# A change to a kernel

A Trainium2 kernel in raw Bass. Each change is traced through the code before it is run; then its result is given, and at the end why.

## The inputs

From the reference program:

~~~python
D_MODEL = 1024
BATCH = 1
SEQ = 512
DEPTH = 1
D_MIX = D_MODEL
GLA_HEADS = 4
GLA_DV = D_MIX // 2 // GLA_HEADS
GLA_DK = GLA_DV // 2
GLA_LOWRANK = 16
GLA_TAU = 16.0
GLA_CHUNK = 64
SWA_HEADS = 8
SWA_KV_HEADS = 2
SWA_HD = (D_MIX - GLA_HEADS * GLA_DV) // SWA_HEADS
SWA_WINDOW = 128
D_FF = 2816
CONV_K = 3
EPS = 1e-6
GLA_Q = GLA_HEADS * GLA_DK
GLA_K = GLA_HEADS * GLA_DK
GLA_V = GLA_HEADS * GLA_DV
GLA_R = GLA_HEADS * GLA_DV
SWA_Q = SWA_HEADS * SWA_HD
SWA_K = SWA_KV_HEADS * SWA_HD
SWA_V = SWA_KV_HEADS * SWA_HD
SPLITS = (GLA_Q, GLA_K, GLA_V, GLA_R, GLA_LOWRANK, SWA_Q, SWA_K, SWA_V)
P_IN = sum(SPLITS)
DEPTH_2 = 2
HEAD_DIM = 64
FOX_HEADS = 8
NSA_HEADS = 8
NSA_KV_GROUPS = 2
NSA_GROUP_SIZE = NSA_HEADS // NSA_KV_GROUPS
CMP_BLOCK = 32
CMP_STRIDE = 16
SLC_BLOCK = 64
N_SELECT = 16
WINDOW = 512
Q_BLOCK = 128
POOL_WINDOWS = (2, 4, 8, 16)
POOL_GROUP = D_MODEL // len(POOL_WINDOWS)
FFN_HIDDEN = -(-8 * D_MODEL // (3 * 256)) * 256
RMS_EPS = 1e-6
BIG = 1e30
def setup_inputs(seed=0):
    out = dict(first_inputs(seed))
    for name, value in second_inputs(seed + 1).items():
        if name != "x":
            out[name + "_2"] = value
    return out
def setup_inputs(seed=0):
    import zlib
    import numpy as np
    out = dict(_drawn_inputs(seed))
    spreads = {}
    factors = {'b_alpha': 2.935,
     'gla_norm': 5.276,
     'q_norm': 8.0,
     'k_norm': 8.0,
     'sinks': 33.816,
     'ffn_norm': 3.578,
     'conv_b': 3.412,
     'nsa_cmp_pe_2': 6.157,
     'pool_scale_2': 3.695}
    for name, (base, spread) in spreads.items():
        noise = np.random.default_rng([zlib.crc32(name.encode()), seed]).standard_normal(out[name].shape)
        drawn = base * np.exp(spread * noise) if base else spread * noise
        out[name] = __import__('jax').numpy.asarray(drawn.astype(out[name].dtype))
    for name, factor in factors.items():
        out[name] = (out[name] * factor).astype(out[name].dtype)
    return out
~~~

## The kernel

This version passes the check below. Parts that the changes do not touch are left out, as marked.

~~~python
import numpy as np
import concourse.bass as bass
from concourse import mybir
from contextlib import ExitStack
P = 128
S = 512
D = 1024
KD = D // P
FF = 2816
KF = FF // P
WU = 8
EPS = 1e-6
# ... lines 13 to 22 left out
RAW, SPL = 4, 2
PHASES = [("in_a", 19), ("out_a", 8), ("up_a", 44), ("down_a", 22), ("in_b", 23), ("out_b", 8),
          ("up_b0", 44), ("down_b0", 22), ("pool", 2), ("up_b1", 44), ("down_b1", 22)]
FIRST, COUNT, ORDER = {}, {}, [p[0] for p in PHASES]
_n = 0
for _name, _c in PHASES:
    FIRST[_name], COUNT[_name] = _n, _c
# ... lines 30 to 37 left out
def raw_loaded(n):
    return 16 * sum(LOADS[n % RAW:n + 1:RAW])
# ... lines 40 to 77 left out
def build(nc, xT, vecs, conv, sinks, w_alpha2, pe, cmp_w1, cmp_w2, weights, yT, flow=FLOW):
# ... lines 79 to 84 left out
    with ctx:
# ... lines 86 to 89 left out
        raw = [sb(f"raw{i}", [P, WU * P]) for i in range(RAW)]
# ... lines 91 to 199 left out
        raw_ready = [sem(f"raw_ready{i}") for i in range(RAW)]
        hi_done, lo_done, unit_done = sem("hi_done"), sem("lo_done"), sem("unit_done")
# ... lines 202 to 286 left out
        def raw_of(n):
            return raw[n % RAW][:, :].rearrange("p (k c) -> p k c", c=S // 2) if n == POOL_1 else raw[n % RAW][:, :]
        def whigh(n):
            if n == 2:
                return oh[:, 0:WU * P]
            if n == POOL_1:
                return map_pieces(alo, 8)
            if n in KEPT:
                return hhi[:, KEPT[n] * WU * P:KEPT[n] * WU * P + WU * P]
            return ahi[:, (16 + 2 * EXTRA[n]) * S:(18 + 2 * EXTRA[n]) * S] if n in EXTRA else whi[n % SPL][:, :]
        def wlow(n):
            if n == 2:
                return ol[:, 0:WU * P]
            if n == POOL_1:
                return map_pieces(alo, 12)
            if n in KEPT:
                return hlo[:, KEPT[n] * WU * P:KEPT[n] * WU * P + WU * P]
            return alo[:, (16 + 2 * EXTRA[n]) * S:(18 + 2 * EXTRA[n]) * S] if n in EXTRA else wlo[n % SPL][:, :]
# ... lines 305 to 443 left out
        def _(sp):
# ... lines 445 to 450 left out
            def head_pair(t, n):
                first, c = SOURCE["q"] + 2 * (t % 2), HD * (t // 2)
                sp.dma_start(raw[n % RAW][:, :].rearrange("p (j a c) -> p j a c", a=2, c=HD),
                             weights["in_b"][first:first + 2, :, :].rearrange("a p (j c) -> p j a c", c=P)
                             [:, :, :, c:c + HD]).then_inc(raw_ready[n % RAW], 16)
            def source(p, u):
                return SOURCE[UNITS_B[u]] if p == "in_b" else SOURCE_A[UNITS_A[u]] if p == "in_a" else u
            for p in names:
                n0 = FIRST[p]
                def load(u, i, p=p, n0=n0):
                    n = n0 + u
                    if n >= RAW:
                        sp.wait_ge(lo_done, n - RAW + 1 + 4 * i)
                    if p == "in_b" and UNITS_B[u][0] == "q":
                        head_pair(int(UNITS_B[u][1]), n)
                    else:
                        for first, end, t, c in pieces(p, source(p, u)):
                            sp.dma_start(raw[n % RAW][:, first * P:end * P],
                                         weights[p][bass.ds(t + 4 * i, 1), :, c * P:(c + end - first) * P]
                                         .rearrange("a p c -> (a p) c")).then_inc(raw_ready[n % RAW], 16)
# ... lines 471 to 489 left out
        def _(pool):
# ... lines 491 to 517 left out
            fill(select(distA[:, :], [[-1, 2 * P]], P, 1, ALU.is_ge, BIG))
            select(distA[:, :], [[1, 2 * P]], -1, -1, ALU.is_ge, BIG).then_inc(const_a, 1)
            if "in_a" in names:
                for k in range(1, len(PAIRS_A) + 1):
                    w = P * min(PAIRS_A[k - 1][1] + 1, 2)
                    pool.wait_ge(A["rec"], k)
                    for s in (2 * k - 2, 2 * k - 1):
                        part = pA[:, s % 6, 2 * P - w:2 * P]
                        pool.tensor_scalar(part, part, fcA[:, s:s + 1], invc[:, 0:1], ALU.mult, ALU.mult
                                           ).then_inc(A["scaled"], 1)
            if has_b:
                pool.wait_ge(unit_done, mix_unit + 1)
                for half in range(2):
                    rows = slice(HD * half, HD * half + HD)
                    for kv in range(2):
                        pool.dma_start(cw1[rows, kv, :].rearrange("p (l h) -> p l h", h=HD),
                                       cmp_w1[kv].rearrange("d (l a h) -> d a l h", a=2, h=HD)[:, half]).then_inc(ld_cmp, 16)
                        pool.dma_start(cw2[rows, kv * HD:kv * HD + HD], cmp_w2[kv]).then_inc(ld_cmp, 16)
                        pool.dma_start(cpe[rows, kv * 32:kv * 32 + 32], pe[kv]).then_inc(ld_cmp, 16)
                for buf in (kca[:, :, :], kcb[:, :, :], vcs[:, :, :, :], csr[:, :]):
                    fill(pool.memset(buf.bitcast(f32), 0.0))
                fill(pool.memset(gluv[:, :, :, :], 0.0))
                fill(pool.memset(triang[:, :], 0.0))
                fill(select(triang[:, :], [[-1, P]], 0, 1, ALU.is_ge, -1e32))
                fill(pool.iota(distB[:, :], [[8, S]], -8 * (S - P), -8, allow_small_or_imprecise_dtypes=True))
                fill(select(distB[:, :], [[-1, S]], S - P, 1, ALU.is_ge, -8 * BIG))
                dc = distC[:, :].rearrange("p (b n) -> p b n", n=32)
                pat = [[P, NB], [-16, 32]]
                fill(pool.iota(dc, pat, -31, 1, allow_small_or_imprecise_dtypes=True))
                fill(select(dc, pat, -31, 1, ALU.is_ge, BIG))
                fill(pool.memset(dc[:, :, NCMP:32], BIG))
                fill(pool.memset(seen[:, :], 1.0))
                select(seen[:, :], [[0, 32]], -31, 1, ALU.is_ge, 0.0).then_inc(const_b, 1)
                def over_keys(v):
                    return v.rearrange("p (g n) -> p g n", n=1).broadcast_to([P, 8, 32])
                pg = pc[:, :, :].rearrange("p h (b n) -> p (h b) n", n=32)
                pool.wait_ge(B["gate"], 3)
                for k in range(STEPS_B):
                    for s in (2 * k - 2, 2 * k - 1) if 0 <= k - 1 < NPAIR else []:
                        kind, t, hh, b = item(s)
                        w = P * (b + 1)
                        pool.wait_ge(B["fac"], k)
                        if kind == "fox":
                            pool.tensor_scalar(ptile(s)[:, 0:w], ptile(s)[:, 0:w], fcB[:, s:s + 1], invc[:, 0:1],
                                               ALU.mult, ALU.mult).then_inc(B["scaled"], 1)
                        else:
                            c = HD * b + 32 + 3 * (2 * t + hh) + (1 if kind == "slc" else 2)
                            pool.tensor_scalar(ptile(s)[:, 0:w], ptile(s)[:, 0:w], fcB[:, s:s + 1], gates[:, c:c + 1],
                                               ALU.mult, ALU.mult).then_inc(B["scaled"], 1)
                    for t in range(4):
                        if k == nsa_at(t) + 1:
                            pool.wait_ge(B["cmp"], 5 * t + 1)
                            pool.tensor_tensor(pg, pg, over_keys(cst[:, 0:8]), ALU.subtract).then_inc(B["cmp_pool"], 1)
                        if k == nsa_at(t) + 3:
                            pool.wait_ge(B["cmp"], 5 * t + 5)
                            pool.tensor_tensor(pg, pg, over_keys(cst[:, 8:16]), ALU.mult).then_inc(B["cmp_pool"], 1)
                    for u in finished_at("in_b", k - 1) if k else []:
                        n = mix_unit + u + 2
                        pool.wait_ge(hi_done, n + 1)
                        pool.wait_ge(lo_done, n)
                        pool.tensor_tensor(wlo[n % SPL][:, :], raw[n % RAW][:, :], whi[n % SPL][:, :].bitcast(f32),
                                           ALU.subtract).then_inc(lo_done, 1)
            def lower(e):
                base = H_BASE[e]
                for m in range(KD):
                    pool.wait_ge(h_hi, base + m + 1)
                    pool.wait_ge(hx_ready, 8 * RAMP.index(e) + m + 1)
                    pool.tensor_tensor(tile(hlo, m), hx[:, m % 2, :], tile(hhi, m).bitcast(f32), ALU.subtract
                                       ).then_inc(h_lo, 1)
            if "up_b0" in names:
                lower(4)
            if "pool" in names:
                pool.wait_ge(unit_done, FIRST["down_b0"] + 1)
                for g in range(NPOOL):
                    w = 2 << g
                    pair = band[:, 2 * g:2 * g + 2, :]
                    fill(pool.memset(pair, 1.0 / w))
                    fill(pool.tensor_copy(band[:, 2 * g + 1, 0:w - 1], invc[:, 0:w - 1]))
                    fill(select(pair, [[0, 2], [-1, P + MAXW]], w - 1, 1, ALU.is_ge, 0.0))
                fill(select(band[:, :, :], [[0, 2 * NPOOL], [1, P + MAXW]], 0, -1, ALU.is_ge, 0.0))
# ... lines 598 to 603 stand in the diff
                for half in range(2):
                    for m in ON_POOL:
                        pool.wait_ge(last_scaled, KD * half + m + 1)
                        pool.tensor_tensor(half_tile(x, m, half), half_tile(x, m, half), half_tile(mt, m, half), ALU.add
                                           ).then_inc(last_added, 1)
        @block.scalar
        def _(act):
            def split_hi(n, i):
                act.wait_ge(raw_ready[n % RAW], raw_loaded(n) + 16 * i)
                if n in EXTRA:
                    act.wait_ge(unit_done, n - EXTRA[n] - 7 if n < FIRST["pool"] else FIRST["pool"])
                elif n in KEPT:
                    act.wait_ge(unit_done, KEPT_AFTER[n])
                elif n in END_LAST:
                    act.wait_ge(unit_done, END_LAST[n])
                elif n == POOL_0:
                    act.wait_ge(unit_done, FIRST["down_b0"] + END_UNIT + 1)
                elif n == POOL_1:
                    act.wait_ge(half_done, HALF_BASE["down_b0"] + 2)
                elif EXTRA.get(n - AHEAD, SPL) < SPL:
                    act.wait_ge(unit_done, n - AHEAD - EXTRA[n - AHEAD])
                elif n > SPL:
                    act.wait_ge(unit_done, n - SPL + 1 + 4 * i)
                act.activation(whigh(n), raw_of(n), ACT.Copy).then_inc(hi_done, 1)
            def evacuate(p, u, i):
                n = FIRST[p] + u
                if p[:2] == "in":
                    return
                if p[:2] == "up":
                    if u % 2:
                        hidden(p, u, i)
                elif p[:4] == "down":
                    if u in DOWN_END:
                        m = DOWN_END[u]
                        if m in DOWN_INNER:
                            act.wait_ge(down_done, DOWN_BASE[p] + DOWN_INNER.index(m) + 1)
                        else:
                            act.wait_ge(unit_done, n + 1)
                        normalized(p, m, m % 4, None)
                elif p[:3] == "out":
                    act.wait_ge(unit_done, n + 1)
                    normalized(p, u, out_bank(p, u), None)
            def normalized(p, m, bank, scale):
                if p in XMODE:
                    act.wait_ge(evac[p], m + 1)
                if m >= 2:
                    act.wait_ge(sq_used, sq_base[p] + m - 1)
                src = tile(x, m) if p in XMODE else ps[:, bank, :]
                scale = 1.0 if scale is None else scale
                if p in XMODE:
                    act.activation(tile(hhi, m), tile(x, m), ACT.Copy, scale=col(GAIN[NEXT[p]], m)).then_inc(h_hi, 1)
                act.activation(sq[:, m % 2, :], src, ACT.Square, scale=scale).then_inc(sq_ready, 1)
                if p not in XMODE and not (p == "pool" and m < DVE_COPIES):
                    act.activation(tile(mt, m), ps[:, bank, :], ACT.Copy).then_inc(evac[p], 1)
            def hidden(p, u, i):
                k, f, fi = hid, u // 2, 2 * i
                done = pair_base[p] + f + fi
                if f >= 1 or p != "up_a":
                    act.wait_ge(k["prod"], done)
                if p == "up_a":
                    for s in range(2):
                        c = f + s * KF
                        act.wait_ge(evac[p], u + s + 4 * i)
                        act.activation(cvt[:, s, :], pre[:, s, :], ACT.Identity,
                                       bias=convw[:, bass.ds(3 * 2 * KF + c + fi, 1)],
                                       scale=convw[:, bass.ds(2 * 2 * KF + c + fi, 1)]).then_inc(k["tap2"], 1)
                    act.wait_ge(k["tap0"], 2 * f + 1 + 2 * fi)
                    act.activation(sil[:, :], cvt[:, 0, :], ACT.Silu).then_inc(k["silu"], 1)
                else:
                    act.wait_ge(evac[p], u + 4 * i)
                    act.activation(sil[:, :], pre[:, 0, :], ACT.Silu).then_inc(k["silu"], 1)
                act.wait_ge(k["prod"], done + 1)
                act.activation(tile(ahi, f + fi), gated[:, :], ACT.Copy).then_inc(k["ahi"], 1)
            def gemm(p):
                n0, count = FIRST[p], ALONE.get(p, COUNT[p])
                if p[:2] == "up":
                    act.preload_act_table(ACT.Silu)
                if p[:4] == "down":
                    act.preload_act_table_set(LN_EXP)
                def step(u, i):
# ... lines 684 to 1063 left out
        def _(dve):
            def split_lo(n, i):
                dve.wait_ge(hi_done, n + 1 + 4 * i)
                dve.tensor_tensor(wlow(n), raw_of(n), whigh(n).bitcast(f32),
                                  ALU.subtract).then_inc(lo_done, 1)
# ... lines 1069 to 1131 left out
            def hidden(p, u, i):
# ... lines 1133 to 1144 left out
                if p == "up_a" and u == COUNT[p] - 1:
                    split_lo(FIRST[p] + u + 2, 0)
# ... lines 1147 to 1169 left out
                dve.tensor_tensor(tile(alo, f + fi), gated[:, :], tile(ahi, f + fi).bitcast(f32),
                                  ALU.subtract).then_inc(k["alo"], 1)
            def gemm(p):
# ... lines 1173 to 1175 left out
                def step(u, i):
                    split_lo(n0 + u, i)
# ... lines 1178 to 1181 left out
                if n0 in EXTRA:
                    split_lo(n0 + AHEAD + 1, 0)
# ... lines 1184 to 1189 left out
                if p in IN_HALVES:
                    units(dve, first, END_UNIT + 3, count, step)
                    for u in range(END_UNIT + 3, COUNT[p]):
                        split_lo(n0 + u, 0)
# ... lines 1194 to 1197 left out
                for k in range(2):
                    if k == 0 and n0 + count in EXTRA:
                        split_lo(n0 + count, 0)
# ... lines 1201 to 1203 left out
                    if n0 + count in EXTRA:
                        for n in range(n0 + count + 1, n0 + count + AHEAD) if k == 0 else [n0 + count + AHEAD]:
                            split_lo(n, 0)
                    elif n0 + count + k < n_units:
                        split_lo(n0 + count + k, 0)
            def clear_sum(p):
                e = next(e for e, q in STREAMED.items() if q == p)
                dve.memset(sumsq[:, :], 0.0).then_inc(zeroed, 1)
                dve.wait_ge(zeroed, sorted(STREAMED).index(e) + 1)
            def beside(p, u):
                evacuate(p, u, 0)
                n = FIRST[p] + u + 2
                if n < n_units:
                    split_lo(n, 0)
            def norm(e):
                if e == 0:
                    dve.wait_ge(ld_gain, 16)
                    for m in range(KD):
                        lower(e, H_BASE[e], m)
                    split_lo(1, 0)
                    split_lo(2, 0)
                    for m in range(1, KD):
                        squares_added(e, m)
            def squares_added(e, m):
                k = SUMMED.index(e)
                dve.wait_ge(ramp_sq, 8 * k + m + 1)
                if m >= 2:
                    dve.wait_ge(ramp_sum, 7 * k + m - 1)
                dve.tensor_tensor(sumsq[:, :] if m == KD - 1 else ps[:, BANK_MS, :], sq[:, m % 2, :],
                                  ps[:, BANK_MS, :], ALU.add).then_inc(ramp_sum, 1)
            def lower(e, base, m):
                dve.wait_ge(h_hi, base + m + 1)
                dve.scalar_tensor_tensor(out=tile(hlo, m), in0=tile(x, m), scalar=col(GAIN[e], m),
                                         in1=tile(hhi, m).bitcast(f32), op0=ALU.mult, op1=ALU.subtract
                                         ).then_inc(h_lo, 1)
            def post(e):
                if e == LAST:
                    return
                dve.wait_ge(rstd_ready, e + 1)
                ramp(e)
            def half_summed(p, m, half):
                q, cols = m + 2 * half, HALVES[half]
                dve.wait_ge(sq_ready, sq_base[p] + q + 1)
                dve.wait_ge(sq_used, sq_base[p] + q)
                dve.tensor_tensor(sumsq[:, cols], sumsq[:, cols], sq[:, q % 2, cols], ALU.add).then_inc(sq_used, 1)
            def handover():
                p = "down_b0"
                def half_lower(m, half):
                    dve.wait_ge(h_hi, H_BASE[6] + KD * half + m + 1)
                    dve.scalar_tensor_tensor(out=half_tile(alo, m, half), in0=half_tile(x, m, half), scalar=col(GAIN[6], m),
                                             in1=half_tile(ahi, m, half).bitcast(f32), op0=ALU.mult, op1=ALU.subtract
                                             ).then_inc(h_lo, 1)
                def half_post(m, half):
                    y = half_tile(mt, m, half)
                    dve.scalar_tensor_tensor(out=y, in0=y, scalar=col(GAIN[5], m), in1=rstd[:, HALVES[half]],
                                             op0=ALU.mult, op1=ALU.mult).then_inc(post_done, 1)
                    if m >= 1:
                        half_lower(m - 1, half)
                    dve.wait_ge(post_done, X_BASE[5] + KD * half + m + 1)
                    dve.tensor_tensor(half_tile(x, m, half), half_tile(x, m, half), y, ALU.add).then_inc(x_done, 1)
                half_summed(p, 6, 0)
                def squares_added_up(i):
                    dve.wait_ge(bsq_ready, 2 * i + 2)
                    if i >= 2:
                        dve.wait_ge(squares_sum, i - 1)
                    dve.tensor_tensor(square_pair(0), square_pair(0), square_pair(i), ALU.add).then_inc(squares_sum, 1)
                half_summed(p, 7, 0)
                dve.wait_ge(rstd_ready, 6)
                dve.wait_ge(evac[p], KD)
                for m in range(KD):
                    half_post(m, 0)
                    if m == 1:
                        split_lo(POOL_0, 0)
                    if m == 4:
                        squares_added_up(1)
                        half_summed(p, 6, 1)
                    if m == 6:
                        squares_added_up(2)
                half_summed(p, 7, 1)
                half_lower(KD - 1, 0)
                squares_added_up(3)
                split_lo(POOL_1, 0)
                dve.wait_ge(rstd_ready, 7)
                dve.wait_ge(evac[p], KD + 2)
# ... lines 1288 to 1293 stand in the diff
                clear_sum("pool")
            def z_out(half, g):
                dve.wait_ge(*map_done(half, g))
                for b in range(2 * half + ACT_Z[half, g], 2 * half + 2):
                    dve.tensor_scalar(zt[:, b, g * GW:g * GW + GW],
                                      ps[:, Z_BANK[g][half], (b % 2) * GW:(b % 2) * GW + GW],
                                      rcol[:, b:b + 1], None, ALU.mult).then_inc(B["zc_dve"], 1)
            def ramp(e):
                base = X_BASE[e]
                for m in range(KD):
                    out = ps[:, BANKS_T[m % 2], :]
                    if m >= 2:
                        dve.wait_ge(x_done, base + m - 1)
                    dve.scalar_tensor_tensor(out=out, in0=tile(mt, m),
                                             scalar=gscale[:, m:m + 1] if e == 7 else col(GAIN[e], m),
                                             in1=ps[:, BANK_RSTD, :], op0=ALU.mult, op1=ALU.mult).then_inc(post_done, 1)
                    dve.wait_ge(post_done, base + m + 1)
                    dve.tensor_tensor(tile(x, m), tile(x, m), out, ALU.add).then_inc(x_done, 1)
                    if m >= 3:
                        squares_added(e + 1, m - 2)
                squares_added(e + 1, KD - 2)
                squares_added(e + 1, KD - 1)
            def ending(p):
                for half in range(2):
                    for m in END_ROWS:
                        half_summed(p, m, half)
                    last_post(half)
            def last_post(half):
                dve.wait_ge(rstd_ready, LAST + half + 1)
                dve.wait_ge(evac[ENDING], END_ROWS[0] + 2 * half + 2)
                for m in range(KD):
                    k = ON_DVE.index(m) if m in ON_DVE else None
                    done = len(ON_DVE) * half + (k or 0)
                    if k is not None and done >= 2:
                        dve.wait_ge(last_sum, done - 1)
                    out = half_tile(mt, m, half) if k is None else ps[:, BANKS_T[done % 2], HALVES[half]]
                    dve.scalar_tensor_tensor(out=out, in0=half_tile(mt, m, half), scalar=col(GAIN[LAST], m),
                                             in1=ps[:, BANK_RSTD, HALVES[half]], op0=ALU.mult, op1=ALU.mult
                                             ).then_inc(last_scaled, 1)
                    if k is not None:
                        dve.wait_ge(last_scaled, KD * half + m + 1)
                        dve.tensor_tensor(half_tile(x, m, half), half_tile(x, m, half), out, ALU.add).then_inc(last_sum, 1)
            def mix_a():
                p = "in_a"
                def normed(i):
                    name = NORMS[i]
                    out = tile(za, ZGV + name) if i >= 5 else arow(name)
                    gain = "gla_norm" if i >= 5 else "k_norm" if i == 0 else "q_norm"
                    dve.wait_ge(A["nrstd"], i + 1)
                    if i >= 5:
                        dve.wait_ge(A["oc"], name + 1)
                    else:
                        dve.wait_ge(evac[p], UNIT_A[name] + 1)
                    dve.scalar_tensor_tensor(out=out, in0=out, scalar=col(gain), in1=rst2[:, i % 2, :],
                                             op0=ALU.mult, op1=ALU.mult).then_inc(A["nq"], 1)
                gk, gq = za[:, ZGK * S:ZGK * S + 2 * S], za[:, ZGQ * S:ZGQ * S + 2 * S]
                dve.wait_ge(ld_vec, 48)
                for t in range(2):
                    dve.wait_ge(A["logit"], t + 1)
                    dve.tensor_scalar(tile(la, t), ps[:, 6 + t, :], col("b_alpha", t), None, ALU.add
                                      ).then_inc(A["logit_b"], 1)
                beside(p, 6)
                normed(0)
                normed(1)
                dve.wait_ge(A["lsig"], 3)
                dve.scalar_tensor_tensor(out=la[:, :], in0=la[:, :], scalar=0.0, in1=eb[:, :], op0=ALU.min,
                                         op1=ALU.subtract).then_inc(A["decay"], 1)
                dve.wait_ge(A["decay"], 1)
                for t in range(2):
                    dve.tensor_tensor_scan(tile(cum, t), segm[:, :], tile(la, t), 0.0, ALU.mult, ALU.add
                                           ).then_inc(A["decay"], 1)
                    beside(p, 7 + t)
                dve.wait_ge(A["decay"], 3)
                for t in range(2):
                    cv = tile(cum, t).rearrange("p (n c) -> p n c", c=CHUNK)
                    ev = tile(kd, t).rearrange("p (n c) -> p n c", c=CHUNK)
                    dve.tensor_tensor(ev, cv[:, :, CHUNK - 1:CHUNK].broadcast_to([P, NCH, CHUNK]), cv,
                                      ALU.subtract).then_inc(A["rest"], 1)
                dve.wait_ge(A["bias"], NHEADS)
                dve.tensor_scalar(biasA[:, :, 2 * P:2 * P + 1], sink[:, :].rearrange("p (h a) -> p h a", a=1), 8.0, None,
# ... lines 1374 to 1390 left out
                for k in range(STEPS_A):
# ... lines 1392 to 1427 left out
                    if k >= 6 and k % 4 == 2:
                        t = k // 4 - 1
                        dve.wait_ge(A["ohi"], t + 1)
                        dve.tensor_tensor(tile(ol, 4 + t), ps[:, 4, :], tile(oh, 4 + t).bitcast(f32), ALU.subtract
                                          ).then_inc(A["olo"], 1)
                    for u in ended(p, k):
                        n = FIRST[p] + u + 2
                        split_lo(n, 0)
                for u in finished_at(p, STEPS_A - 1):
                    beside(p, u)
                for h in range(5):
# ... lines 1439 to 1443 left out
                    if h:
                        dve.wait_ge(A["ohi"], 4 + h)
                        dve.tensor_tensor(tile(ol, h - 1), tile(za, ZGV + h - 1), tile(oh, h - 1).bitcast(f32), ALU.subtract
                                          ).then_inc(A["olo"], 1)
            def mix_b():
                p = "in_b"
                def convert(i):
# ... lines 1451 to 1453 left out
                    dve.scalar_tensor_tensor(out=dst[other, :], in0=zrow(name)[own, :], scalar=conv_scale(name, h),
                                             in1=dst[own, :].bitcast(f32), op0=ALU.mult, op1=ALU.subtract
                                             ).then_inc(B["conv_lo"], 1)
                def values(j, bank, out):
                    v = out.rearrange("p b h c -> p (b h) c")
                    dve.wait_ge(B["v_hi"], j + 1)
                    return dve.tensor_tensor(v[:, :, HD:P], ps[:, bank, :].rearrange("p (a d) -> p a d", d=HD),
                                             v[:, :, 0:HD].bitcast(f32), ALU.subtract)
# ... lines 1462 to 1470 left out
                dve.scalar_tensor_tensor(out=pB[0:8, 0, :], in0=pB[0:8, 0, :], scalar=0.0, in1=pB[0:8, 1, :],
                                         op0=ALU.min, op1=ALU.subtract).then_inc(B["forget"], 1)
# ... lines 1473 to 1487 left out
                dve.tensor_tensor(csr[32:40, :], pB[0:8, 2, :], csr[0:8, :].bitcast(f32), ALU.subtract
                                  ).then_inc(B["forget"], 1)
                evacuate(p, 9, 0)
                for g in range(2):
                    own, other = halves(g)
                    dve.wait_ge(B["cm_hi"], 2 * g + 2)
                    for dst, rows in ((kca, other), (kcb, own)):
                        dve.tensor_tensor(dst[rows, g, 0:NCMP], ps[own, 4, 0:NCMP], kca[own, g, 0:NCMP].bitcast(f32),
                                          ALU.subtract).then_inc(B["cm_lo"], 1)
# ... lines 1497 to 1499 left out
                for k in range(STEPS_B):
# ... lines 1501 to 1507 left out
                            w = P * (b + 1)
                            if kind == "fox":
                                dve.wait_ge(B["misc_free"], MISC_NO["nc", t, hh] + 1)
                                bias, scale = ncb[:, hh, 0:w], -0.125
                            else:
                                bias, scale = distB[:, S - w:S], -0.125 * SLOPE[2 * t + hh]
                            dve.wait_ge(B["s"], s + 1)
                            if s >= 6:
                                dve.wait_ge(B["t"], s - 5)
                            dve.tensor_tensor_reduce(out=ptile(s)[:, 0:w], in0=ps[:, s % 2, 0:w], in1=bias,
                                                     scale=scale, scalar=3e38, op0=ALU.add, op1=ALU.min,
                                                     accum_out=nmB[:, s:s + 1]).then_inc(B["m"], 1)
                    if k == 0:
                        for b in range(NB):
                            r = slice(32 * b, 32 * b + 32)
                            dve.wait_ge(B["cm_hi"], 4 + b + 1)
                            dve.tensor_tensor(vcs[r, b, :, HD:P], ps[r, 2:4, 0:HD],
                                              vcs[r, b, :, 0:HD].bitcast(f32), ALU.subtract).then_inc(B["cm_lo"], 1)
                        split_lo(FIRST[p] + 11, 0)
                    if 0 <= k - 2 < NPAIR:
                        j = k - 2
                        for s in (2 * j, 2 * j + 1):
                            n = item(s)[3] + 1
                            dve.wait_ge(B["hi"], s + 1)
                            dve.tensor_tensor(ptl[:, j % 2, 0:n, s % 2, :],
                                              ps[:, 2 + s % 2, 0:n * P].rearrange("p (j q) -> p j q", q=P),
                                              pth[:, j % 2, 0:n, s % 2, :].bitcast(f32), ALU.subtract
                                              ).then_inc(B["lo"], 1)
                    for o, (last, kind, t, c) in enumerate(FILLS):
                        if last + 4 == k:
                            dve.wait_ge(B["half"], o + 1)
                            part, rest = ps[0:HD, 4 + o % 2, :], sq[0:HD, o % 2, :]
                            if kind == "fox":
                                dve.tensor_tensor(outf[HD * c:HD * c + HD, t * S:t * S + S], part, rest, ALU.add
                                                  ).then_inc(B["on"], 1)
                            for hh in range(2) if kind == "nsa" else []:
                                q, r = (4 + (2 * t + hh) % 4) * S + 2 * P * c, HD * (t // 2)
                                part4, rest4 = [v.rearrange("p (b h q) -> p b h q", h=2, q=P)[:, :, hh, :]
                                                for v in (part, rest)]
                                dve.tensor_tensor(outf[r:r + HD, q:q + 2 * P]
                                                  .rearrange("p (b q) -> p b q", q=P), part4, rest4, ALU.add
                                                  ).then_inc(B["on"], 1)
                    for i in range(len(CONV)):
                        if CONV_AT[i] == k:
                            convert(i)
                    for t in range(4):
                        cmp = B["cmp"]
                        if k == nsa_at(t):
                            dve.wait_ge(B["misc"], MISC_NO["cs", t, 0] + 1)
                            dve.scalar_tensor_tensor(out=pc[:, :, :],
                                                     in0=distC[:, :].rearrange("p (h c) -> p h c", h=1)
                                                     .broadcast_to([P, 2, P]), scalar=-8.0,
                                                     in1=ps[:, 7, 0:2 * P].rearrange("p (h c) -> p h c", c=P),
                                                     op0=ALU.mult, op1=ALU.add).then_inc(B["misc_free"], 1)
                        if k == nsa_at(t) + 1:
                            dve.wait_ge(B["misc_free"], MISC_NO["cs", t, 0] + 1)
                            dve.tensor_reduce(cmax, pg, AX.X, ALU.max).then_inc(cmp, 1)
                        if k == nsa_at(t) + 3:
                            dve.wait_ge(B["cexp"], 2 * t + 2)
                            dve.tensor_reduce(csum, pg, AX.X, ALU.add).then_inc(cmp, 1)
                            dve.wait_ge(cmp, 5 * t + 2)
                            dve.reciprocal(csum, csum).then_inc(cmp, 1)
                            dve.wait_ge(cmp, 5 * t + 3)
                            cg = gv[:, :, 32 + 6 * t:38 + 6 * t].rearrange("p b (h r) -> p h b r", r=3)[:, :, :, 0]
                            cv = csum.rearrange("p (h b) -> p h b", b=NB)
                            dve.tensor_tensor(cv, cv, cg, ALU.mult).then_inc(cmp, 2)
                    for kind, t, h in misc_at(k):
                        if kind == "ct":
                            dve.wait_ge(B["ct_hi"], t + 1)
                            dve.tensor_tensor(pcl[:, :], ps[:, 7, 0:2 * P], pch[:, :].bitcast(f32), ALU.subtract
                                              ).then_inc(B["misc_free"], 1)
                        if kind == "fv":
                            values(2 + t, 7, fvs).then_inc(B["misc_free"], 1)
                    for j, m in enumerate(OUT_ORDER):
                        if SPLIT_AT[j] == k:
                            dve.wait_ge(B["ohi"], j + 1)
                            dve.tensor_tensor(tile(hlo, m), tile(outf, m), tile(hhi, m).bitcast(f32), ALU.subtract
                                              ).then_inc(B["olo"], 1)
                    for u in finished_at(p, k):
                        evacuate(p, u, 0)
# ... lines 1588 to 1606 stand in the diff
            for kind, what in flow:
                if kind == "norm":
                    if what == 0:
                        split_lo(0, 0)
                    norm(what)
                elif what == "pool":
                    pool_layer()
                elif kind == "gemm":
                    gemm(what)
                elif kind == "post":
                    post(what)
                elif kind == "mix_a":
                    mix_a()
                elif kind == "mix_b":
                    mix_b()
        @block.tensor
        def _(pe_):
            def three(out, n, j, hi, lo, start, stop):
                wh, wl = whigh(n)[:, j * P:j * P + P], wlow(n)[:, j * P:j * P + P]
                pe_.matmul(out, wh, hi, start=start, stop=False)
                pe_.matmul(out, wh, lo, start=False, stop=False)
                return pe_.matmul(out, wl, hi, start=False, stop=stop)
            def operand_ready(p, k):
                if p in RSTD_OF:
                    pe_.wait_ge(h_lo, H_BASE[RSTD_OF[p]] + k + 1)
                else:
                    pe_.wait_ge(A["olo"] if p == "out_a" else B["olo"], k + 1)
            def block_mm(p, u, j, bank, first, last):
                hi, lo = tile(hhi, j), tile(hlo, j)
                if p == "out_a":
                    hi, lo = tile(oh, j), tile(ol, j)
                return three(ps[:, bank, :], FIRST[p] + u, j, hi, lo, first, last)
            def beside(p, start, end):
                for g in range(start, end):
                    u, j = ALONE[p] + g // 8, g % 8
                    if j == 0:
                        pe_.wait_ge(lo_done, FIRST[p] + u + 1)
                        if unit_bank(p, u) < 4:
                            pe_.wait_ge(evac[p], u - 3)
                        elif unit_bank(p, u - 1) == 6:
                            pe_.wait_ge(evac[p], u)
                    last = block_mm(p, u, j, unit_bank(p, u), j == 0, j == 7)
                    if j == 7:
                        last.then_inc(unit_done, 1)
            def gemm(p):
                n0 = FIRST[p]
                up = {"down_a": "up_a", "down_b0": "up_b0", "down_b1": "up_b1"}.get(p)
                def step(u, i):
                    n = n0 + u
                    if n in EXTRA:
                        if u == 0:
                            ramp(p)
                        return
                    if n < 2:
                        if n == 0:
                            opening()
                        return
                    pe_.wait_ge(lo_done, n + 1 + 4 * i)
                    if up:
                        if u == 0:
                            pe_.wait_ge(hid["alo"], pair_base[up] + KF - 1)
                        for j in range(WU):
                            m, r = (WU * u + j) // KF, (WU * u + j) % KF
                            if r == 0 and m >= 4:
                                pe_.wait_ge(evac[p], m - 3)
                            if m == 0 and r == KF - 1:
                                pe_.wait_ge(hid["alo"], pair_base[up] + KF)
                            last = three(ps[:, m % 4, :], n, j, tile(ahi, r), tile(alo, r), r == 0, r == KF - 1)
                            if r == KF - 1 and j < WU - 1:
                                last.then_inc(down_done, 1)
                        last.then_inc(unit_done, 1)
                        return
                    if u >= 4:
                        pe_.wait_ge(evac[p], u - 3 + 4 * i)
                    e = RSTD_OF.get(p)
                    order = {"out_a": [4, 5, 6, 7, 0, 1, 2, 3], "out_b": OUT_ORDER}.get(p, range(KD))
                    for k, j in enumerate(order):
                        if u < 2 and k < EARLY.get(p, 0):
                            continue
                        if u == 0:
# ... lines 1687 to 1699 left out
            def ending(p):
                n0 = FIRST[p]
                def block(g, out, cols, first, last):
                    n, j, r = n0 + g // WU, g % WU, g % KF
                    wh, wl = whigh(n)[:, j * P:j * P + P], wlow(n)[:, j * P:j * P + P]
# ... lines 1705 to 1708 left out
                pe_.wait_ge(lo_done, n0 + END_UNIT + 1)
# ... lines 1710 to 1712 left out
                for half in range(2):
                    for m in END_ROWS:
                        pe_.wait_ge(evac[p], m - 3 if half == 0 else m - 1)
                        for g in range(KF * m, KF * m + KF):
                            if g % WU == 0:
                                pe_.wait_ge(lo_done, n0 + g // WU + 1)
# ... lines 1719 to 1732 left out
            def opening():
# ... lines 1734 to 1736 left out
                for u, j in [(u, j) for u in range(2) for j in range(KD)]:
                    if j == 0:
                        pe_.wait_ge(lo_done, u + 1)
# ... lines 1740 to 1743 left out
            def keep_clock(e, count):
                n = FIRST[FED[e + 1]]
                pe_.wait_ge(lo_done, n + 1)
                for k in range(count):
                    pe_.matmul(ps[:, 0, :], whigh(n)[:, 0:P], whigh(n)[:, 0:S], start=True, stop=True)
            def ramp(p):
                n0, base = FIRST[p], H_BASE[RSTD_OF[p]]
                def low(k):
                    pe_.wait_ge(h_lo, base + k + 1)
                    for u in range(AHEAD):
                        last = pe_.matmul(ps[:, u, :], whigh(n0 + u)[:, k * P:k * P + P], tile(hlo, k), start=False,
# ... lines 1755 to 1757 left out
                pe_.wait_ge(lo_done, n0 + AHEAD)
                for k in range(KD):
                    pe_.wait_ge(h_hi, base + k + 1)
                    for u in range(AHEAD):
                        for part, w in enumerate((whigh(n0 + u), wlow(n0 + u))):
# ... lines 1763 to 1776 left out
            def mix_a():
# ... lines 1778 to 1899 left out
                for u in range(2):
                    pe_.wait_ge(lo_done, FIRST["out_a"] + u + 1)
# ... lines 1902 to 1904 left out
            def mix_b():
# ... lines 1906 to 1938 left out
                def early(j):
# ... lines 1940 to 1943 left out
                    for u in range(2):
                        if j == 0:
                            pe_.wait_ge(lo_done, FIRST["out_b"] + u + 1)
# ... lines 1947 to 2054 left out
            def pool_layer():
# ... lines 2056 to 2063 left out
                def linear(half, g):
                    n = FIRST[p] + g // 2
                    pe_.wait_ge(lo_done, n + 1)
                    for b in (2 * half, 2 * half + 1):
                        out = ps[:, Z_BANK[g][half], (b % 2) * GW:(b % 2) * GW + GW]
                        for k in range(2):
# ... lines 2070 to 2073 left out
                            if g < 2:
                                c = (g % 2) * 2 * GW + k * GW
                                wh, wl = whigh(n)[:, c:c + GW], wlow(n)[:, c:c + GW]
# ... lines 2077 to 2204 left out
~~~

## The check

Each version is built for the chip and then run in the instruction-level simulator with its race detector on. The run must end, and the outputs must be finite and agree with the reference within bounds. A version can fail by a data race, a semaphore race, a deadlock, NaN or inf, wrong values, a read of memory that it has not written, or a refusal by the build. The simulator fills memory that was never written with NaN and refuses most reads of bytes that still belong to an earlier tile. The race detector takes semaphore waits and drains, with what follows from them, as order. Queue order serves between TensorE's matmuls and transposes, except in the row-tile case below; on another engine it does not order a compute instruction's write after an earlier compute instruction's read, whatever the distance. It also counts as data races, when nothing orders them, two engines on one PSUM bank and 32-partition quadrant, reads included; two matmuls from different row tiles of one tiling mode into one bank and quadrant; and two Pool instructions in which different Q7 cores both read or both write the same 16 partitions, the cores being counted from each operand's start partition. A wait on an engine's compute instruction covers its earlier compute instructions. Most reads of SBUF or PSUM bytes last written under another tensor's name are refused, padding included.

## Change 1, to the kernel above

~~~diff
--- before.py
+++ after.py
@@ -598,6 +598,10 @@
                 pool.tensor_tensor(band[:, :, 0:P], band[:, :, 0:P],
                                    ident[:, :].rearrange("p (a t) -> p a t", a=1).broadcast_to([P, 2 * NPOOL, P]),
                                    ALU.subtract).then_inc(B["band"], 1)
+                n = FIRST["pool"] + 3
+                pool.wait_ge(hi_done, n + 1)
+                pool.wait_ge(lo_done, n)
+                pool.tensor_tensor(wlow(n), raw[n % RAW][:, :], whigh(n).bitcast(f32), ALU.subtract).then_inc(lo_done, 1)
             if "up_b1" in names:
                 lower(8)
             if flow[-1] == ("post", LAST):
@@ -1288,6 +1292,7 @@
                 for m in range(KD):
                     half_post(m, 1)
                 half_lower(KD - 1, 1)
+                split_lo(FIRST["pool"] + 2, 0)
                 dve.wait_ge(rcol_ready, 1)
                 z_out(0, 2)
                 z_out(0, 3)
@@ -1588,19 +1593,17 @@
             def pool_layer():
                 p = "pool"
                 handover()
-                split_lo(FIRST[p] + 2, 0)
                 dve.tensor_tensor(gscale[:, :], vec[:, VEC["pool_scale"]:VEC["pool_scale"] + KD],
                                   vec[:, VEC[GAIN[7]]:VEC[GAIN[7]] + KD], ALU.mult).then_inc(B["gscale"], 1)
                 dve.wait_ge(rcol_ready, 2)
                 for g in range(NPOOL):
                     z_out(1, g)
-                split_lo(FIRST[p] + 3, 0)
                 for m in range(KD):
                     residual(p, m, MEAN_BANK[m])
                     if m < DVE_COPIES:
                         dve.tensor_copy(tile(mt, m), ps[:, MEAN_BANK[m], :]).then_inc(B["mcopy"], 1)
-                    if m == 2:
-                        split_lo(FIRST[p] + 4, 0)
+                dve.wait_ge(lo_done, FIRST[p] + 4)
+                split_lo(FIRST[p] + 4, 0)
                 split_lo(FIRST[p] + 5, 0)
                 dve.wait_ge(B["gscale"], 1)
                 dve.wait_ge(B["mcopy"], DVE_COPIES)
~~~

### Trace

1. The hunks, in order.
 - Pool hunk (598): after the `B["band"]` subtract, `n = FIRST["pool"] + 3`, waits on `hi_done` and `lo_done`, then a Pool subtract with operands `wlo(n)`, `raw[n % RAW]`, `whigh(n)`, incrementing `lo_done`.
 - DVE hunk (1288): `split_lo(FIRST["pool"] + 2, 0)` moves into `handover`, before the wait on `rcol_ready` 1.
 - DVE hunk (1593): the old splits of +2, +3 and +4 leave; `wait_ge(lo_done, FIRST[p] + 4)`, then the split of +4, now follow the residual loop.

2. Unit numbers. The counts 19, 8, 44, 22, 23, 8, 44, 22 sum to 190, so `FIRST["pool"]` is 190 and `up_b1` starts at 192. The moved units are 192, 193 and 194. Unit 195 stays on DVE.

3. Is the count in `lo_done` still in unit order? DVE's split of 192 brings it to 193. Pool has `pool.wait_ge(lo_done, n)` with n = 193, and raises it to 194. DVE has `dve.wait_ge(lo_done, FIRST[p] + 4)`, which is 194, before its split of 194 raises it to 195. Each increment by one engine is ordered behind the other's by a wait, so a later `lo_done` wait is met by a unique prefix. No semaphore race here.

4. Is the raw slot safe? 193 % 4 is 1. Activation's `split_hi` waits on `raw_ready[1]` before its `hi_done` increment, and Pool waits `hi_done` 194, so the load is ordered before Pool's read. The next load of slot 1 is unit 197, which waits `lo_done` 197 - 4 + 1 = 194. That value needs Pool's own increment. The slot closes.

5. Which low buffer is meant for 193? `wlow(n)` chooses among `ol`, `hlo`, `alo` and `wlo[n % SPL][:, :]`. The definition of `EXTRA` is left out. If 193 is in it, Activation's branch waits `unit_done` at `FIRST["pool"]`, 190, so the `down_b0` readers of the upper `alo` tiles are finished before `hi_done` 194, and Pool inherits that order.

6. Does the actual operand reach that choice? The new line is `pool.tensor_tensor(wlo(n), raw[n % RAW][:, :], ...`. It writes `wlo(n)`, not `wlow(n)`. The name `wlo` is an indexed collection: `wlow` ends in `else wlo[n % SPL][:, :]`, and the same Pool function has `pool.tensor_tensor(wlo[n % SPL][:, :], raw[n % RAW][:, :], ...`. Both select a buffer by an integer and then slice it, exactly as `raw[n % RAW][:, :]` does, and `raw` is printed as a list. The accessor functions printed are `raw_of`, `whigh` and `wlow`; none is called `wlo`. The line creating `wlo` is left out, but an object subscripted this way is a list of tensors, and calling a list raises a Python TypeError while the Pool block is traced.

7. Can that line be skipped? It lies under `if "pool" in names:` and has no further condition. `PHASES` contains `"pool"`, so the full flow reaches it. No instruction stream is then completed, and nothing reaches the simulator.

8. Engine legality, apart from the name. The operands intended are SBUF tensors; the Trainium skill's GPSIMD page forbids only PSUM operands to that engine, and the earlier Pool subtract has the same form. The shape [128, 1024] fits `WU * P`. Nothing else on this line would refuse.

9. Could the moved DVE split of 192 deadlock? It needs `hi_done` 193, from Activation. Raw slot 0 for 192 is loaded at `lo_done` 189, and the wait before `hi_done` is `unit_done` 190 if 192 is in `EXTRA`. DVE has already passed `rstd_ready` 7. Whether Activation reaches that split before something needing `z_out(0, 2)` lies in lines 684 to 1063, which are left out; this stays open.

10. Could the delay of 194 starve `residual`? Loads of 195, 196 and 197 need `lo_done` 192, 193 and 194, all available without the split of 194. Unit 198 needs 195, and that unit belongs to `up_b1`. The printed lines give no cycle. Pool's wait sits before `lower(8)`, which is for the following ramp, so it holds nothing printed that 192 or 193 requires.

11. Weighing. The semaphore hand-off between DVE and Pool is sound as printed, and the open position of Activation's split is only a possible deadlock. The call `wlo(n)` on an indexed collection comes earlier and does not depend on any schedule: building the kernel should stop with an error at the new Pool instruction. The forecast is a failed build.

Verdict before the run: the build refuses it (chance of passing: 5 in 100).

### Result

The version passed the check. It also gave the right result on a Trainium2 chip.

## Why change 1 passed

A near version failed with a semaphore race:

~~~text
SemaphoreRace: DVE (I-5359) increments semaphore 105:lo_done from 194 to 195 and is not ordered after SP (I-12151)'s wait for it >= 194, which can be met by Pool (I-1055) (incremented it to 194) and also by this update: on hardware the wait may pass after either.
~~~

From that version to this one:

~~~diff
--- before.py
+++ after.py
@@ -1603,4 +1603,5 @@
                     if m < DVE_COPIES:
                         dve.tensor_copy(tile(mt, m), ps[:, MEAN_BANK[m], :]).then_inc(B["mcopy"], 1)
+                dve.wait_ge(lo_done, FIRST[p] + 4)
                 split_lo(FIRST[p] + 4, 0)
                 split_lo(FIRST[p] + 5, 0)
~~~

The riskiest point is `lo_done` now having two producers in this stretch. `FIRST["pool"]` is 190. DVE's split of 192 brings the count to 193. Pool's `pool.wait_ge(lo_done, n)`, with n = 193, holds its subtract until then and raises it to 194. `dve.wait_ge(lo_done, FIRST[p] + 4)` holds DVE's split of 194 until Pool's increment, so that split can only move the count from 194 to 195.

The near version differs by that one DVE wait. Its message names DVE (I-5359) going from 194 to 195 and SP (I-12151) waiting for 194, which Pool (I-1055) or DVE could meet. By `n - RAW + 1`, a load waiting for 194 is unit 197, which overwrites raw slot 1, the slot Pool reads for 193. With no order, DVE's increment could have stood in for Pool's and released that load early (not run as an actual corruption).

The rule, from the message: a wait must not be satisfiable by either of two increments that nothing orders. The operand is `wlow(n)`, the defined accessor, and the run built.

The trace in hindsight. Step 6 went wrong. It reads the new line as `pool.tensor_tensor(wlo(n), ...`, but the diff prints `pool.tensor_tensor(wlow(n), raw[n % RAW][:, :], ...`, and `def wlow(n):` stands among the printed lines. Step 1 already carried the misreading; it was never compared with the diff. Steps 7 and 11 built the refusal on it, and step 5, which speaks of `wlow(n)`, contradicts it.

Step 3 had the deciding fact: the DVE wait for 194 and Pool's wait for 193 put the two producers in order. Step 4 tied 194 to the load of 197. Together they were the reason to forecast a pass. The counts in steps 2, 4, 9 and 10 recount correctly. Step 9's open deadlock did not occur: the run ended.

To carry over. When part of a counting semaphore's sequence moves to a second engine, check that each producer's increment is ordered after the other's preceding increments, for example by a wait for their count, or after every wait that those increments are meant to meet. Copy the operand from the diff letter by letter before calling it undefined.
